# A change to a kernel

A Trainium2 kernel in raw Bass. Each change is traced through the code before it is run; then its result is given, and at the end why.

## The inputs

From the reference program:

~~~python
D_MODEL = 1024
BATCH = 1
SEQ = 256
DEPTH = 2
D_FF = 2816
NORM_EPS = 1e-6
N_BRANCH = 3
RW_HEADS = 8
RW_HEAD_DIM = 64
RW_WIDTH = RW_HEADS * RW_HEAD_DIM
RW_DECAY_RANK = 64
RW_ICL_RANK = 64
RW_VRES_RANK = 32
RW_GATE_RANK = 128
RW_GN_EPS = 64e-5
CV_CHANNELS = 512
CONV_TAPS = 31
CV_LN_EPS = 1e-5
MLA_HEADS = 8
MLA_Q_RANK = 384
MLA_KV_RANK = 256
MLA_NOPE = 64
MLA_ROPE = 32
MLA_QK = MLA_NOPE + MLA_ROPE
MLA_V = 64
ROPE_THETA = 10000.0
Q_BLOCK = 128
RW_COLS = 3 * RW_WIDTH + 2 * RW_DECAY_RANK + 2 * RW_ICL_RANK + RW_GATE_RANK
CV_COLS = 2 * CV_CHANNELS
MLA_COLS = MLA_Q_RANK + MLA_KV_RANK + MLA_ROPE
GATE_COLS = N_BRANCH * D_MODEL
N_IN = RW_COLS + CV_COLS + MLA_COLS + GATE_COLS
kernel_name = 'hybrid_rwkv7_conformer_mla_encoder'
~~~

The reference program's inputs, by name, type and shape:

~~~text
x: float32 [1, 256, 1024]
positions: int32 [1, 256]
norm_ffn1: float32 [2, 1024]
ffn1_w1: float32 [2, 1024, 2816]
ffn1_w3: float32 [2, 1024, 2816]
ffn1_w2: float32 [2, 2816, 1024]
norm_mix: float32 [2, 1024]
w_in: float32 [2, 1024, 6688]
rw_mu: float32 [2, 1920]
rw_w0: float32 [2, 2, 512]
rw_w_up: float32 [2, 2, 64, 512]
rw_a0: float32 [2, 2, 512]
rw_a_up: float32 [2, 2, 64, 512]
rw_g_up: float32 [2, 128, 512]
rw_k_k: float32 [2, 512]
rw_k_a: float32 [2, 512]
rw_r_k: float32 [2, 8, 64]
rw_v0: float32 [1, 512]
rw_v_down: float32 [1, 1024, 32]
rw_v_up: float32 [1, 32, 512]
rw_gn_g: float32 [2, 512]
rw_gn_b: float32 [2, 512]
rw_w_branch: float32 [2, 512, 1024]
cv_dw_w: float32 [2, 31, 512]
cv_dw_b: float32 [2, 512]
cv_ln_g: float32 [2, 512]
cv_ln_b: float32 [2, 512]
cv_w_branch: float32 [2, 512, 1024]
mla_q_norm: float32 [2, 384]
mla_w_uq: float32 [2, 384, 768]
mla_kv_norm: float32 [2, 256]
mla_w_ukv: float32 [2, 256, 1024]
mla_qk_q_g: float32 [2, 96]
mla_qk_k_g: float32 [2, 96]
mla_w_branch: float32 [2, 512, 1024]
w_o: float32 [2, 1024, 1024]
norm_ffn2: float32 [2, 1024]
ffn2_w1: float32 [2, 1024, 2816]
ffn2_w3: float32 [2, 1024, 2816]
ffn2_w2: float32 [2, 2816, 1024]
~~~

## The kernel

This version passes the check below. Parts that the changes do not touch are left out, as marked.

~~~python
import numpy as np
from contextlib import ExitStack
import concourse.bass as bass
import concourse.mybir as mybir
F = mybir.dt.float32
R = mybir.dt.float32r
BF = mybir.dt.bfloat16
ALU = mybir.AluOpType
ACT = mybir.ActivationFunctionType
AX = mybir.AxisListType
P = 128
D = 1024
S = 256
DEPTH = 2
FF = 2816
KC = D // P
NFF = FF // P
NT = S // P
# ... lines 19 to 23 left out
RC = RW // P
# ... lines 25 to 45 left out
RAW, HL = 3, 3
# ... lines 47 to 53 left out
BRANCH_ORDER = (2, 1, 0)
# ... lines 55 to 123 left out
                lev[:, d, n - 1] = two(m)
    masks = np.concatenate([v.reshape(P, -1) for v in (tm, m1, lev)], 1).astype(np.float32)
    sc = np.ones((P, 2, S))
    sc[:, 0, ::C] = 0
    sc[:, 1, C - 1::C] = 0
    put("scan", sc)
    freq = 10000.0 ** (-np.arange(0, ROPE, 2) / ROPE)
    f = np.zeros((P, 1))
    f[:, 0] = np.tile(freq, 2 * P // ROPE)
    put("freq", f)
    put("eps", np.tile(np.array([NORM_EPS, GN_EPS, LN_EPS, 0.0]), (P, 1)))
    return c, masks
PIECES = KC
PAIRS = RC
FILL_A = {"latent squares": 12, "latents normed": 24, "squares": 20, "inverse": 10, "turned": 12, "scored": 20}
for _p in range(PAIRS):
    FILL_A.update({("pair", _p): 8, ("turned pair", _p): 6, ("mixed pair", _p): 9 + _p % 2})
FILL_R = {"key sums": 6, "decay": 8, "nu": 5, "values": 13}
for _d in range(2):
    FILL_R.update({("kr", _d): (14, 4)[_d], ("tk", _d): (4, 6)[_d], ("pairs", _d, 0): (5, 12)[_d],
                   ("pairs", _d, 1): (6, 14)[_d], ("x", _d): (4, 20)[_d], ("o", _d): (3, 16)[_d]})
    FILL_R.update({("state", _d, i): n for i, n in enumerate(((2, 4, 4), (10, 8, 6))[_d])})
# ... lines 146 to 151 stand in the diff
        self.pieces, self.done = 0, 0
    def at(self, point, lag=0):
        assert self.points.pop(0) == point, point
        self.pieces += self.plan[point]
        while self.done < self.pieces // self.unit - lag:
            next(self.work)
            self.done += 1
    def finish(self):
        assert not self.points
        while self.done < self.pieces // self.unit:
            next(self.work)
            self.done += 1
class Steps:
    def __init__(self, sem, name, known):
        self.sem, self.name, self.known = sem, name, known
        self.now, self.n, self.layer = {}, 0, 0
    def mark(self, key):
        self.n += 1
        assert key not in self.now, key
        self.now[key] = self.n
        return self.sem, 1
    def at(self, key):
        if self.known is None:
            return self.sem, 1
        total, values = self.known[self.name]
        return self.sem, self.layer * total + values[key]
    def counted(self):
        return self.n, self.now
def program(nc, x, pos, stream, vecs, cst_in, msk_in, lora, wuq_in, wukv_in, out, known):
    ctx = ExitStack()
    with ctx:
# ... lines 183 to 199 left out
        gs = sb("gs", [P, 2, S])
# ... lines 201 to 213 left out
        banks = ctx.enter_context(nc.psum_tensor("banks", [P, 8, 512], F))
        bank = [banks[:, i, :] for i in range(8)]
# ... lines 216 to 230 left out
        merged = view(4 * Q1, KC, S)
# ... lines 232 to 289 left out
        def cc(name, n, at=0, rows=P):
# ... lines 291 to 308 left out
        tile_used = sem("tile_used")
# ... lines 310 to 319 left out
        vec = Steps(sem("vector_step"), "vec", known)
        act = Steps(sem("scalar_step"), "act", known)
        ten = Steps(sem("tensor_step"), "ten", known)
        poo = Steps(sem("pool_step"), "poo", known)
# ... lines 324 to 327 left out
        def layers(eng):
            loop = eng.Fori(0, DEPTH)
            L = loop.__enter__()
            for steps in (vec, act, ten, poo):
# ... lines 332 to 349 left out
                sp.wait_ge(vec.sem, 1 if known is None else (DEPTH - 1) * known["vec"][0] +
                           known["vec"][1][("residual", 1, m)])
# ... lines 352 to 354 left out
        def _(pool):
# ... lines 356 to 358 left out
            def first_norm(base):
                for c in range(1, KC - 1):
# ... lines 361 to 364 left out
                    nc.gpsimd.tensor_tensor(fsq[:, 0, :], fsq[:, 0, :], fsq[:, c, :], ALU.add).then_inc(first_sums, 1)
            def norm(i):
                for c in range(1, KC - 1):
                    pool.wait_ge(*act.at(("squares", i, c)))
                    if c > 1:
                        pool.wait_ge(*poo.at(("sums", i, c - 1)))
                    settled(pool)
                    nc.gpsimd.tensor_tensor(fsq[:, 0, :], fsq[:, 0, :], fsq[:, c, :], ALU.add)\
                        .then_inc(*poo.mark(("sums", i, c)))
# ... lines 374 to 376 left out
            pool.wait_ge(*vec.at(("g lo", 0, 2)))
# ... lines 378 to 385 left out
            for c in range(KC):
                nc.gpsimd.tensor_tensor(fsq[:, c, :], xT[:, c, :], rstd[:, 1, :], ALU.mult)\
                    .then_inc(*poo.mark(("x normed", c)))
            pool.wait_ge(*vec.at(("h lo", KC - 1)))
            settled(pool)
            nc.gpsimd.memset(upad[:, :, 0:HALF], 0.0).then_inc(*poo.mark("pad left"))
            nc.gpsimd.memset(upad[:, :, HALF + S:], 0.0).then_inc(*poo.mark("pad right"))
            pool.wait_ge(*act.at("cv mean"))
            settled(pool)
            for c in range(RC):
                nc.gpsimd.tensor_tensor(cvo[:, c, :], cvo[:, c, :], cv_st[:, 0, :], ALU.subtract)\
                    .then_inc(*poo.mark(("cv centred", c)))
            pool.wait_ge(*vec.at("cv inverse"))
            pool.wait_ge(*act.at("cv squares"))
            pool.wait_ge(*poo.at(("cv centred", RC - 1)))
            settled(pool)
            for c in range(RC):
                nc.gpsimd.tensor_tensor(cvo[:, c, :], cvo[:, c, :], cv_st[:, 1, :], ALU.mult)\
                    .then_inc(*poo.mark(("cv normed", c)))
            for c in range(RC):
                pool.wait_ge(*act.at(("cv weighted", c)))
                settled(pool)
                nc.gpsimd.tensor_tensor(cvo[:, c, :], cvo[:, c, :], cv_sq[:, c, :], ALU.mult)\
                    .then_inc(*poo.mark(("cv act", c)))
            for c in range(RC):
                pool.wait_ge(*act.at(("u hi", 1, c)))
                pool.wait_ge(*poo.at(("cv act", c)))
                settled(pool)
                nc.gpsimd.tensor_tensor(c_lo[:, c, :], cvo[:, c, :], c_hi[:, c, :].bitcast(F), ALU.subtract)\
                    .then_inc(*poo.mark(("u", 1, c)))
            norm(2)
            pool.wait_ge(*vec.at(("hx lo", 2, KC - 1)))
# ... lines 418 to 426 left out
        def _(pe):
            TE = nc.tensor
            def products(o, wh, wl, hi, lo, first, last, **kw):
                TE.matmul(o, wh, hi, start=first, stop=False, **kw)
                TE.matmul(o, wh, lo, start=False, stop=False, **kw)
                return TE.matmul(o, wl, hi, start=False, stop=last, **kw)
            def col_tile(n, slot, o, hi, lo):
                pe.wait_ge(lo_ready, n + 1 + RAW)
                for k in range(KC):
                    last = products(o, whi[:, slot, k * P:(k + 1) * P], wlo[:, slot, k * P:(k + 1) * P],
                                    hi[:, k, :], lo[:, k, :], k == 0, k == KC - 1)
                last.then_inc(tile_used, 1)
            def first_tiles(part, hi, lo, tiles):
                for n, _, _, _ in tiles:
                    pe.wait_ge(lo_ready, n + 1 + RAW)
                for k in range(KC):
                    pe.wait_ge(*part(k))
                    for n, slot, o, clear in tiles:
                        last = products(o, whi[:, slot, k * P:(k + 1) * P], wlo[:, slot, k * P:(k + 1) * P],
                                        hi[:, k, :], lo[:, k, :], k == 0 and clear, k == KC - 1,
# ... lines 447 to 454 left out
            def norm(i):
# ... lines 456 to 459 left out
                else:
                    pe.wait_ge(*act.at(("squares", i, KC - 1)))
                    pe.wait_ge(*poo.at(("sums", i, KC - 2)))
# ... lines 463 to 465 left out
            def ffn(f, tile0):
                t0 = L * TILES + tile0
                first_tiles((lambda k: (first_lo, L * KC + (k + 1))) if f == 0 else (lambda k: vec.at(("hx lo", 2, k))),
# ... lines 469 to 478 left out
                for b in range(KC * NFF):
# ... lines 480 to 483 left out
                    if m == 0:
                        pe.wait_ge(*vec.at(("g lo", f, j)))
# ... lines 486 to 496 left out
            first_tiles(lambda k: vec.at(("hx lo", 1, k)), hx_hi, hx_lo,
# ... lines 498 to 502 left out
            def tile_pieces(n, o):
                pe.wait_ge(lo_ready, L * TILES + n + 1 + RAW)
                for k in range(KC):
                    if n == T_CV:
                        pe.wait_ge(*vec.at(("h lo", k)))
                    last = products(o, whi[:, n % HL, k * P:(k + 1) * P], wlo[:, n % HL, k * P:(k + 1) * P],
                                    h_hi[:, k, :], h_lo[:, k, :], k == 0, k == KC - 1)
                    if k == KC - 1:
                        last.then_inc(tile_used, 1)
                    yield
            def fill_a():
                for n in range(T_CV, T_BR):
                    if n < T_RW:
                        c, e = (n - T_CV) // 2, (n - T_CV) % 2
                        if c >= 2 and e == 0:
                            pe.wait_ge(*vec.at(("glu", c - 2)))
                        yield from tile_pieces(n, bank[6 + c % 2][:, e * S:(e + 1) * S])
                    else:
                        i = n - T_RW
                        if i < 2:
                            pe.wait_ge(*vec.at(("glu", RC - 2 + i)))
                        else:
                            pe.wait_ge(*act.at(("column", n - 2)))
# ... lines 526 to 534 stand in the diff
                        if late:
                            pe.wait_ge(*vec.at(("merge", BRANCH_ORDER[back // KC], back % KC)))
                            yield from tile_pieces(gates + e, bank[bank0 + (c + e) % nb][:, S:2 * S])
                    pe.wait_ge(lo_ready, L * TILES + y + 1 + RAW)
                    for e in range(2):
# ... lines 540 to 548 stand in the diff
                            if e == 1 and k == RC - 1:
                                last.then_inc(tile_used, 1)
                            yield
                    if not late:
                        for e in range(2):
                            yield from tile_pieces(gates + e, bank[bank0 + (c + e) % nb][:, S:2 * S])
            def fill_r():
                pe.wait_ge(*act.at(("column", T_VD - 1)))
# ... lines 557 to 563 stand in the diff
            fa.at("latent squares")
            pe.wait_ge(*act.at("latent squares"))
            for a, b, o in ((0, QC, 0), (QC, QC + KVC, S)):
                for c in range(a, b):
                    m = TE.matmul(bank[0][:, o:o + S], cc("ones", P), sq_lat[:, c, :], start=c == a, stop=c == b - 1)
            m.then_inc(*ten.mark("latent norms"))
            fa.at("latents normed")
            pe.wait_ge(*vec.at("latents normed"))
            pe.wait_ge(uk_in, L * 32 + 32)
            for j in range(PAIRS):
                for c in range(KVC):
                    m = TE.matmul(bank[2 + j // 2][:, (j % 2) * S:(j % 2 + 1) * S], wukv[:, c, j * P:(j + 1) * P],
                                  lat[:, QC + c, :], start=c == 0, stop=c == KVC - 1)
                if j % 2:
                    m.then_inc(*ten.mark(("k", j // 2)))
            for j in range(2):
                for c in range(QC):
                    m = TE.matmul(bank[0][:, j * S:(j + 1) * S], wuq[:, c, RW + j * P:RW + (j + 1) * P], lat[:, c, :],
                                  start=c == 0, stop=c == QC - 1)
            m.then_inc(*ten.mark("q rotary"))
            for j in range(PAIRS):
                for c in range(QC):
                    m = TE.matmul(bank[4 + j // 2][:, (j % 2) * S:(j % 2 + 1) * S], wuq[:, c, j * P:(j + 1) * P],
# ... lines 587 to 592 left out
            m.then_inc(*ten.mark("k turned"))
# ... lines 594 to 598 left out
            fa.at("squares")
# ... lines 600 to 611 left out
            fa.at("inverse")
# ... lines 613 to 634 left out
            m.then_inc(*ten.mark("q turned"))
# ... lines 636 to 640 left out
            fa.at("turned")
# ... lines 642 to 676 left out
            fa.at("scored")
            for p in range(PAIRS):
                if p + 1 < PAIRS:
                    scores(p + 1)
                fa.at(("pair", p))
                turn(p)
                fa.at(("turned pair", p))
                mix(p)
                fa.at(("mixed pair", p))
# ... lines 686 to 710 left out
            for d in range(2):
# ... lines 712 to 765 left out
                for q in QUADS:
# ... lines 767 to 769 left out
                    order = [(*m, t, e) for t in range(NT) for i in range(2) for m in members(q)[i::2]
                             for e in range(2)]
                    for x, h, r, j, t, e in order:
# ... lines 773 to 775 left out
                    for x, h, r, j, t, e in order:
# ... lines 777 to 780 left out
                    for x, h, r, j, t, e in order:
# ... lines 782 to 786 left out
                    m.then_inc(*ten.mark(("turned pairs", d, q)))
# ... lines 788 to 867 left out
                if d == 0:
                    pe.wait_ge(*act.at(("sw", 1)))
                    lora(1, 1, (2, 5))
                    pe.wait_ge(*vec.at(("conv", *CONV_TAPS[-1][::-1])))
# ... lines 872 to 929 left out
            pe.wait_ge(*vec.at(("merge", 0, KC - 3)))
            first_tiles(lambda k: vec.at(("m lo", k)), m_hi, m_lo,
                        [(L * TILES + T_WO + e, (T_WO + e) % HL, bank[4 + e][:, 0:S], True) for e in range(2)])
            for c in range(2, KC):
                pe.wait_ge(*vec.at(("x mixed", c - 4) if c >= 4 else ("merge", 0, KC - 4 + c)))
# ... lines 935 to 943 left out
        def _(sc):
            SE = nc.scalar
            def hi(L, m):
                sc.wait_ge(raw_in[m % RAW], (L * (TILES // RAW) + (m // RAW + 1)) * 16)
                sc.wait_ge(tile_used, L * TILES + (m + 1))
                SE.copy(whi[:, m % HL, :], raw[:, m % RAW, :]).then_inc(hi_ready, 1)
# ... lines 950 to 953 left out
            for m in range(HL):
                hi(0, m)
            for c in range(KC):
                SE.activation(fsq[:, c, :], xT[:, c, :], ACT.Square).then_inc(first_squares, 1)
            SE.preload_act_table(ACT.Sigmoid)
            loop, L = layers(sc)
            def used(n):
                sc.wait_ge(tile_used, L * TILES + n + 1 + HL)
            def chunk(i, c):
# ... lines 963 to 968 left out
                sc.wait_ge(*vec.at(("residual", 0, c) if i == 1 else ("x mixed", c)))
                SE.mul(hx_hi[:, c, :], xT[:, c, :], vv("norm_mix" if i == 1 else "norm_ffn2", c))\
                    .then_inc(*act.mark(("hx hi", i, c)))
                SE.activation(fsq[:, c, :], xT[:, c, :], ACT.Square).then_inc(*act.mark(("squares", i, c)))
            def root(i):
# ... lines 974 to 977 left out
                SE.preload_act_table(ACT.Sigmoid)
            def ffn(f, tile0):
                def sig(j):
                    sc.wait_ge(*vec.at(("ab", f, j)))
                    SE.activation(g_s[:, j % 2, :], ab[:, j % 3, 0, :], ACT.Sigmoid).then_inc(*act.mark(("sig", f, j)))
                def g_round(j):
                    sc.wait_ge(*vec.at(("glu", f, j)))
                    SE.copy(gg[:, j, 0, :], g_f[:, j % 2, :]).then_inc(*act.mark(("g hi", f, j)))
                for j in range(NFF):
                    hi(L, tile0 + 2 * j + HL)
                    if j > 1:
                        sig(j - 1)
                    hi(L, tile0 + 2 * j + 1 + HL)
# ... lines 991 to 997 left out
                for n in range(NFF):
                    hi(L, tile0 + 2 * NFF + n + HL)
                    if n in DOWN_ENDS:
                        chunk(1 if f == 0 else 0, DOWN_ENDS.index(n))
                    if f == 0 and n == ROPE_AT + 11:
# ... lines 1003 to 1006 left out
                        SE.preload_act_table(ACT.Sigmoid)
            def h_round(c):
                sc.wait_ge(*poo.at(("x normed", c)))
                SE.mul(h_hi[:, c, :], fsq[:, c, :], vv("norm_mix", c)).then_inc(*act.mark(("h hi", c)))
            ffn(0, T_FFN1)
            hi(L, T_MLA + HL)
            root(1)
            hi(L, T_MLA + 1 + HL)
            hi(L, T_MLA + 2 + HL)
            for a, b in ((0, 2), (2, 5), (5, KC)):
                for c in range(a, b):
                    h_round(c)
                hi(L, T_MLA + (3 if a == 0 else 4 if a == 2 else 5) + HL)
            def fill_a():
                for n in range(T_CV, T_BR):
                    src = bank[6 + (n - T_RW) % 2]
                    used(n)
                    if n < T_RW:
                        if (n - T_CV) % 2:
                            c = (n - T_CV) // 2
                            if c >= 2:
                                sc.wait_ge(*vec.at(("glu", c - 2)))
                            SE.activation(gs[:, c % 2, :], bank[6 + c % 2][:, S:2 * S], ACT.Sigmoid)\
                                .then_inc(*act.mark(("column", n)))
                    elif n < T_VD:
                        i = n - T_RW
                        sc.wait_ge(*(vec.at(("mixed", i - 4) if i >= 4 else "pp edges")))
                        SE.copy(pp[:, i % 4, 1:S + 1], src[:, 0:S])
                        SE.mul(pt[:, i % 4, :], src[:, 0:S], mus[:, 0, i:i + 1]).then_inc(*act.mark(("column", n)))
                    else:
                        sc.wait_ge(*vec.at(("mixed", N_RW - 1)))
                        SE.copy(wag[0:32, 3, :], src[0:32, 0:S]).then_inc(*act.mark(("column", n)))
                    hi(L, n + HL)
                    yield
            def branch_tiles(order, b, bank0, nb):
# ... lines 1042 to 1047 stand in the diff
                    yield
                    for e in range(2):
                        back = KC * order + c + e - 2
                        if back >= 0:
                            sc.wait_ge(*vec.at(("merge", BRANCH_ORDER[back // KC], back % KC)))
                        else:
                            sc.wait_ge(*vec.at(("glu", RC + back)))
                        used(n + 2 if order == 2 else n + 1 + e)
                        SE.activation(gs[:, e, :], bank[bank0 + (c + e) % nb][:, S:2 * S], ACT.Sigmoid)\
                            .then_inc(*act.mark(("gate", b, c + e)))
                        if order < 2 or e == 1:
                            hi(L, n + 1 + e + HL)
                        if order == 2 and c + e >= 2:
                            m_round(c + e - 2)
                        yield
            def m_round(c):
                sc.wait_ge(*vec.at(("merge", 0, c)))
                SE.copy(m_hi[:, c, :], merged[:, c, :]).then_inc(*act.mark(("m hi", c)))
            def fill_r():
                yield from branch_tiles(0, 2, 6, 2)
                yield from branch_tiles(1, 1, 6, 2)
            fa = Filling(FILL_A, fill_a(), PIECES)
            fr = Filling(FILL_R, fill_r(), PIECES)
# ... lines 1071 to 1074 left out
            fa.at("latent squares")
# ... lines 1076 to 1079 left out
            fa.at("latents normed")
# ... lines 1081 to 1095 left out
            for t in range(NT):
                sc.wait_ge(*ten.at(("v", t)))
                SE.copy(vm[:, t, :], bank[1 + t][:, :]).then_inc(*act.mark(("v", t)))
            SE.preload_act_table(ACT.Sqrt)
            fa.at("squares")
            sc.wait_ge(*ten.at("sums"))
            SE.activation(rn8[0:2 * SUMS, 0, :], bank[0][0:2 * SUMS, 0:S], ACT.Sqrt, bias=cc("eps", 1, 0, 2 * SUMS),
                          scale=1.0 / QK).then_inc(*act.mark("rms"))
            SE.preload_act_table(ACT.Exp)
            fa.at("inverse")
            fa.at("turned")
            def exps(p):
                sc.wait_ge(*ten.at(("scores", p)))
                sc.wait_ge(*vec.at(("max", p)))
                if p >= 2:
                    sc.wait_ge(*ten.at(("probT", p - 2, 1)))
                for i in range(2 * NT):
                    e, t = i // NT, i % NT
                    SE.activation(prob[p % 2][:, e, t, :], bank[e][:, t * S:(t + 1) * S], ACT.Exp,
                                  bias=mx[:, p % 2, i:i + 1], scale=SCALE, accum_out=mx[:, p % 2, 4 + i:5 + i])\
                        .then_inc(*act.mark(("exp", p, i)))
            def u_round(j):
# ... lines 1118 to 1142 stand in the diff
            SE.preload_act_table(ACT.Sqrt)
            sc.wait_ge(*ten.at("key sums"))
            SE.activation(rn_rw[0:H, 0, :], bank[4][0:H, 0:S], ACT.Sqrt).then_inc(*act.mark("key rms"))
            SE.preload_act_table(ACT.Sigmoid)
            fr.at("key sums")
            def sw(d, two_banks):
                sc.wait_ge(*ten.at(("lora", d, 0)))
                for c in range(RC):
                    m = SE.activation(tA[:, c, :], bank[two_banks[c // 2]][:, (c % 2) * S:(c % 2 + 1) * S], ACT.Sigmoid,
                                      bias=vv("w0", d * RC + c))
                m.then_inc(*act.mark(("sw", d)))
            def icl(d, two_banks):
                sc.wait_ge(*ten.at(("lora", d, 1)))
                for c in range(RC):
                    m = SE.activation(tB[:, c, :], bank[two_banks[c // 2]][:, (c % 2) * S:(c % 2 + 1) * S], ACT.Sigmoid,
                                      bias=vv("a0", d * RC + c))
                m.then_inc(*act.mark(("icl", d)))
            def exps_of(d):
                SE.preload_act_table(ACT.Exp)
                sc.wait_ge(*vec.at(("before", d)))
                SE.activation(tD, tD, ACT.Exp, scale=-DECAY).then_inc(*act.mark(("wx", d)))
                SE.activation(tA, tC_, ACT.Exp, scale=-DECAY).then_inc(*act.mark(("w", d)))
# ... lines 1165 to 1171 left out
            for d in range(2):
                if d == 0:
# ... lines 1174 to 1177 left out
                    for c in range(RC):
                        m = SE.activation(nu[:, c, :], bank[4 + c // 2][:, (c % 2) * S:(c % 2 + 1) * S], ACT.Sigmoid,
                                          bias=vv("v0", c))
                    m.then_inc(*act.mark("nu"))
                    SE.activation(wag[:, 2, :], wag[:, 2, :], ACT.Sigmoid).then_inc(*act.mark("wag gate"))
                    fr.at("nu")
                if d == 0:
                    exps_of(0)
                    ends(0)
                    SE.preload_act_table(ACT.Sigmoid)
# ... lines 1188 to 1198 left out
                if d:
                    for c in range(RC):
                        sc.wait_ge(*poo.at(("cv normed", c)))
                        SE.activation(cv_sq[:, c, :], cvo[:, c, :], ACT.Sigmoid, bias=vv("ln_b", c), scale=vv("ln_g", c))\
# ... lines 1203 to 1208 left out
                if d:
                    for c in range(RC):
                        sc.wait_ge(*poo.at(("cv act", c)))
                        SE.copy(c_hi[:, c, :], cvo[:, c, :]).then_inc(*act.mark(("u hi", 1, c)))
# ... lines 1213 to 1235 left out
                if d == 0:
                    sc.wait_ge(*poo.at(("cv centred", RC - 1)))
                    SE.activation(cv_sq, cvo, ACT.Square).then_inc(*act.mark("cv squares"))
                fr.at(("state", d, 2))
                if d == 0:
# ... lines 1241 to 1245 left out
                    SE.preload_act_table(ACT.Sigmoid)
# ... lines 1247 to 1253 left out
            SE.preload_act_table(ACT.Sigmoid)
            fr.at("gn sums")
            used(T_BR + RC + KC - 1)
            for c in range(RC):
                sc.wait_ge(*vec.at(("rw out", c)))
                SE.copy(u_hi[:, c, :], osum[:, c, :]).then_inc(*act.mark(("u hi", 0, c)))
# ... lines 1260 to 1263 left out
            for c in range(KC):
                hi(L, T_WO + c + HL)
                chunk(2, c)
            ffn(1, T_FFN2)
            for n in range(T_END, TILES):
                hi(L, n + HL)
            loop.__exit__(None, None, None)
        @block.vector
        def _(ve):
            V = nc.vector
            TT, TS, STT = V.tensor_tensor, V.tensor_scalar, V.scalar_tensor_tensor
            def lo(L, m):
                ve.wait_ge(hi_ready, L * TILES + (m + 1))
                TT(wlo[:, m % HL, :], raw[:, m % RAW, :], whi[:, m % HL, :].bitcast(F), ALU.subtract)\
                    .then_inc(lo_ready, 1)
            for i in range(RAW):
                V.memset(gs[:, 0, i:i + 1], 0.0).then_inc(lo_ready, 1)
# ... lines 1281 to 1286 left out
            for m in range(HL):
                lo(0, m)
# ... lines 1289 to 1291 left out
            TS(mus[:, 0, :], mu, -1.0, 1.0, ALU.mult, ALU.add)
            TS(mus[:, 1, :], mu, 0.5, None, ALU.mult)
            def used(n):
                ve.wait_ge(tile_used, L * TILES + n + 1 + HL)
            def hx_rest(i, c):
# ... lines 1297 to 1300 left out
                else:
                    ve.wait_ge(*act.at(("hx hi", i, c)))
                m = STT(hx_lo[:, c, :], xT[:, c, :], vv(w, c), hx_hi[:, c, :].bitcast(F), ALU.mult, ALU.subtract)
                m.then_inc(*((first_lo, 1) if i == 0 else vec.mark(("hx lo", i, c))))
# ... lines 1305 to 1308 left out
            def angles():
# ... lines 1310 to 1319 left out
                yield
                last()
                step(V.tensor_scalar(ang[:, 0, :], ang[:, 2, :], cc("freq", 1), None, ALU.mult))
                yield
                last()
                step(V.tensor_scalar(ang[:, 3, :], ang[:, 0, :], 1.0 / (2 * np.pi), MAGIC, ALU.mult, ALU.add))
                yield
                last()
                step(V.tensor_scalar(ang[:, 3, :], ang[:, 3, :], MAGIC, None, ALU.subtract))
                yield
                for part in TWO_PI:
                    last()
                    step(V.tensor_scalar(ang[:, 2, :], ang[:, 3, :], -part, None, ALU.mult))
                    yield
                    last()
                    step(V.tensor_tensor(ang[:, 0, :], ang[:, 0, :], ang[:, 2, :], ALU.add))
                    yield
                last()
                step(V.tensor_scalar(ang[:, 1, :], ang[:, 0, :], float(np.pi / 2), None, ALU.add))
                yield
                last()
                step(V.tensor_scalar(ang[:, 3, :], ang[:, 1, :], float(np.pi), float(-2 * np.pi), ALU.is_gt, ALU.mult))
                yield
                last()
                step(V.tensor_tensor(ang[:, 1, :], ang[:, 1, :], ang[:, 3, :], ALU.add))
                yield
# ... lines 1346 to 1348 left out
                yield
            def ffn(f, tile0):
                def scaled(j):
                    used(tile0 + 2 * j + 1)
# ... lines 1353 to 1359 left out
                def g_rest(j):
                    ve.wait_ge(*act.at(("g hi", f, j)))
                    TT(gg[:, j, 1, :], g_f[:, j % 2, :], gg[:, j, 0, :].bitcast(F), ALU.subtract)\
                        .then_inc(*vec.mark(("g lo", f, j)))
                for j in range(NFF):
                    if j > 1:
                        scaled(j - 1)
                    lo(L, tile0 + 2 * j + HL)
                    if j > 1:
                        glu(j - 1)
                    lo(L, tile0 + 2 * j + 1 + HL)
# ... lines 1371 to 1380 left out
                for n in range(NFF):
                    c = DOWN_ENDS.index(n) if n in DOWN_ENDS else None
                    if c is not None:
                        if ((c + 1) * NFF) % KC:
                            ve.wait_ge(*ten.at(("down", f, c)))
                        else:
                            used(tile0 + 2 * NFF + n)
                        STT(xT[:, c, :], bank[6 + c % 2][:, 0:S], 0.5, xT[:, c, :], ALU.mult, ALU.add)\
                            .then_inc(*vec.mark(("half residual", f, c)))
                        ve.wait_ge(*vec.at(("half residual", f, c)))
                        STT(xT[:, c, :], bank[6 + c % 2][:, S:2 * S], 0.5, xT[:, c, :], ALU.mult, ALU.add)\
                            .then_inc(*vec.mark(("residual", f, c)))
                    lo(L, tile0 + 2 * NFF + n + HL)
# ... lines 1394 to 1399 left out
            def latent(i):
                used(T_MLA + i)
                TT(lat[:, i, :] if i < QC + KVC else rope_in, bank[i][:, 0:S], rstd[:, 1, :], ALU.mult)\
                    .then_inc(*vec.mark(("latent", i)))
            def h_rest(c):
                ve.wait_ge(*act.at(("h hi", c)))
                STT(h_lo[:, c, :], fsq[:, c, :], vv("norm_mix", c), h_hi[:, c, :].bitcast(F), ALU.mult, ALU.subtract)\
                    .then_inc(*vec.mark(("h lo", c)))
            ffn(0, T_FFN1)
            lo(L, T_MLA + HL)
            root(1)
            lo(L, T_MLA + 1 + HL)
            latent(0)
            latent(1)
            lo(L, T_MLA + 2 + HL)
            latent(2)
            for i, a, b in ((3, 0, 2), (4, 2, 5), (5, 5, KC)):
                for c in range(a, b):
                    h_rest(c)
                lo(L, T_MLA + i + HL)
# ... lines 1420 to 1422 left out
            def shift_mix(i):
                g, c = i // 4, i % 4
                dst = (r_, k_, v_, wag)[g]
                ve.wait_ge(*act.at(("column", T_RW + i)))
                ve.wait_ge(*vec.at("pp edges"))
                TT(nb[:, c, :], pp[:, c, 0:S], pp[:, c, 2:S + 2], ALU.add).then_inc(*vec.mark(("sum", i)))
                ve.wait_ge(*vec.at(("sum", i)))
                STT(dst[:, c, :], nb[:, c, :], mus[:, 1, i:i + 1], pt[:, c, :], ALU.mult, ALU.add)\
                    .then_inc(*vec.mark(("mixed", i)))
            def fill_a():
                for n in range(T_CV, T_BR):
                    if T_RW <= n < T_VD:
                        shift_mix(n - T_RW)
                    lo(L, n + HL)
                    if n < T_RW and (n - T_CV) % 2:
                        c = (n - T_CV) // 2
                        ve.wait_ge(*act.at(("column", n)))
                        ve.wait_ge(*poo.at("pad right"))
                        TT(upad[:, RC - 1 - c, HALF:HALF + S], gs[:, c % 2, :], bank[6 + c % 2][:, 0:S], ALU.mult)\
                            .then_inc(*vec.mark(("glu", c)))
                    if n >= T_RW:
                        conv(2)
                    yield
            def branch_tiles(order, b, bank0, nb):
# ... lines 1447 to 1452 stand in the diff
                    yield
                    for e in range(2):
                        ve.wait_ge(*act.at(("gate", b, c + e)))
                        y = bank[bank0 + (c + e) % nb][:, 0:S]
                        if order == 0:
                            if c + e == 0:
                                ve.wait_ge(*vec.at(("mixed", N_RW - 1)))
                            TT(merged[:, c + e, :], gs[:, e, :], y, ALU.mult).then_inc(*vec.mark(("merge", b, c + e)))
                        else:
                            TT(gs[:, e, :], gs[:, e, :], y, ALU.mult).then_inc(*vec.mark(("gated", b, c + e)))
                            ve.wait_ge(*vec.at(("gated", b, c + e)))
                            TT(merged[:, c + e, :], merged[:, c + e, :], gs[:, e, :], ALU.add)\
                                .then_inc(*vec.mark(("merge", b, c + e)))
                        if order < 2 or e == 1:
                            lo(L, n + 1 + e + HL)
                        if order == 2 and c + e >= 2:
                            m_rest(c + e - 2)
                        yield
            def fill_r():
                yield from branch_tiles(0, 2, 6, 2)
                yield from branch_tiles(1, 1, 6, 2)
            def m_rest(c):
                ve.wait_ge(*act.at(("m hi", c)))
                TT(m_lo[:, c, :], merged[:, c, :], m_hi[:, c, :].bitcast(F), ALU.subtract)\
                    .then_inc(*vec.mark(("m lo", c)))
            taps = list(CONV_TAPS)
            def conv(count):
                for t, c in [taps.pop(0) for _ in range(min(count, len(taps)))]:
                    src = upad[:, RC - 1 - c, t:t + S]
                    if t == 0:
                        ve.wait_ge(*vec.at(("glu", c)))
                        m = TS(cvo[:, c, :], src, vv("cv_w", c * TAPS), vv("cv_b", c), ALU.mult, ALU.add)
                    else:
                        ve.wait_ge(*vec.at(("conv", c, t - 1)))
                        m = STT(cvo[:, c, :], src, vv("cv_w", c * TAPS + t), cvo[:, c, :], ALU.mult, ALU.add)
                    m.then_inc(*vec.mark(("conv", c, t)))
            fa = Filling(FILL_A, fill_a(), PIECES)
            fr = Filling(FILL_R, fill_r(), PIECES)
            fa.at("latent squares")
# ... lines 1492 to 1499 left out
            fa.at("latents normed")
# ... lines 1501 to 1505 left out
            conv(16)
            ve.wait_ge(*ten.at("k turned"))
# ... lines 1508 to 1510 left out
            TT(kr0, kr0, krt, ALU.add).then_inc(*vec.mark("k rotated"))
            fa.at("squares")
            conv(8)
            ve.wait_ge(*act.at("rms"))
            V.reciprocal(rn8[0:2 * SUMS, 0, :], rn8[0:2 * SUMS, 0, :]).then_inc(*vec.mark("inverse"))
            fa.at("inverse")
            conv(4)
# ... lines 1518 to 1528 left out
            ve.wait_ge(*ten.at("q turned"))
# ... lines 1530 to 1532 left out
            TT(qr, qr, qrt, ALU.add).then_inc(*vec.mark("q rotated"))
            for g in range(2):
                ve.wait_ge(*ten.at(("q spread", g)))
                STT(qn[:, 2 * g:2 * g + 2, :], qn[:, 2 * g:2 * g + 2, :], vv("qk_q_n"), pairs(2 - 2 * g),
                    ALU.mult, ALU.mult).then_inc(*vec.mark(("q normed", g)))
            fa.at("turned")
            def pair_max(p):
                ve.wait_ge(*ten.at(("scores", p)))
                if p >= 2:
                    ve.wait_ge(*vec.at(("prob", p - 2)))
                V.reduce_max(mx[:, p % 2, 0:4], banks[:, 0:2, :].rearrange("p e (t k) -> p (e t) k", t=NT), AX.X)\
                    .then_inc(*vec.mark(("rawmax", p)))
                ve.wait_ge(*vec.at(("rawmax", p)))
                TS(mx[:, p % 2, 0:4], mx[:, p % 2, 0:4], -SCALE, None, ALU.mult).then_inc(*vec.mark(("max", p)))
            def pair_probs(p):
                ve.wait_ge(*act.at(("exp", p, 3)))
                V.reciprocal(mx[:, p % 2, 4:8], mx[:, p % 2, 4:8]).then_inc(*vec.mark(("invsum", p)))
                ve.wait_ge(*vec.at(("invsum", p)))
                a = prob[p % 2].rearrange("p e t k -> p (e t) k")
                TT(a, a, mx[:, p % 2, 4:8].unsqueeze(2).broadcast_to([P, 4, S]), ALU.mult).then_inc(*vec.mark(("prob", p)))
            def u_rest(j):
                ve.wait_ge(*act.at(("u hi", 2, j)))
                TT(u_lo[:, j, :], bank[4 + j % 2][:, 0:S], u_hi[:, j, :].bitcast(F), ALU.subtract)\
                    .then_inc(*vec.mark(("u", 2, j)))
# ... lines 1557 to 1573 stand in the diff
            TS(rn_rw[0:H, 0, :], rn_rw[0:H, 0, :], 1e-12, None, ALU.max).then_inc(*vec.mark("key floor"))
            ve.wait_ge(*vec.at("key floor"))
            V.reciprocal(rn_rw[0:H, 0, :], rn_rw[0:H, 0, :]).then_inc(*vec.mark("key inverse"))
            fr.at("key sums")
            kr_kk = kr[:, :, :, 0, :].rearrange("p c t (e n) -> p (c t) e n", e=2)[:, :, ::-1, :]
            by_chunks = lambda a: a.rearrange("p c (t e n) -> p (c t) e n", e=2, t=NT)
            kr_r = kr[:, :, :, 1, :]
            by_tile = lambda a: a.rearrange("p c (t q) -> p c t q", t=NT)
            def decays(d):
                ve.wait_ge(*act.at(("sw", d)))
                for c in range(RC):
                    m_, s_, o_ = cc("scan", S, d * S), tA[:, c, :], tC_[:, c, :]
                    if d:
                        m_, s_, o_ = (a[:, ::-1] for a in (m_, s_, o_))
                    m = V.tensor_tensor_scan(o_, m_, s_, 0.0, ALU.mult, ALU.add)
                m.then_inc(*vec.mark(("scan", d)))
                ve.wait_ge(*vec.at(("scan", d)))
                TT(tD, tC_, tA, ALU.subtract).then_inc(*vec.mark(("before", d)))
            def products_kk(d):
                ve.wait_ge(*act.at(("wx", d)))
                TT(kr_kk, by_chunks(kk), by_chunks(tD), ALU.mult).then_inc(*vec.mark(("kr kk", d)))
            def kdir(d):
                return kk if d else kds
            def rates(d):
# ... lines 1598 to 1601 left out
                for c in range(RC):
                    m = TS(kt[:, c, :], tB[:, c, :], -1.0, vv("k_a", c), ALU.add, ALU.mult)
                m.then_inc(*vec.mark(("ka", d)))
            def keys(d):
# ... lines 1606 to 1608 left out
                STT(kdir(d), kt, 1.0, k_, ALU.add, ALU.mult).then_inc(*vec.mark(("kdir", d)))
# ... lines 1610 to 1613 left out
            for d in range(2):
                if d == 0:
# ... lines 1616 to 1627 left out
                    STT(v_, v_diff, vv("keep"), v_, ALU.mult, ALU.add).then_inc(*vec.mark("values"))
# ... lines 1629 to 1648 left out
                for q in QUADS:
# ... lines 1650 to 1656 left out
                    ve.wait_ge(*ten.at(("turned pairs", d, q)))
# ... lines 1658 to 1669 left out
                    TT(mn4, mn4, one.unsqueeze(1).unsqueeze(1).broadcast_to([P, 2, 4 * NT, C]), ALU.add)\
                        .then_inc(*vec.mark(("mn", d, q, 0)))
                    fr.at(("pairs", d, q))
                for lv in range(1, LEVELS):
# ... lines 1674 to 1680 left out
                    if d == 0:
                        conv(4)
                    elif lv == 1:
                        TT(v_diff, v_, vfirst[:, :, :], ALU.subtract).then_inc(*vec.mark("first difference"))
                    elif lv == 2:
                        ve.wait_ge(*vec.at("first difference"))
                        STT(vfirst[:, :, :], v_diff, vv("first"), vfirst[:, :, :], ALU.mult, ALU.add)\
                            .then_inc(*vec.mark("first values"))
                    elif lv == 3:
                        TT(kds, kds, kk, ALU.add).then_inc(*vec.mark("kds"))
# ... lines 1691 to 1700 left out
                if d == 0:
                    conv(len(taps))
                fr.at(("x", d))
                if d == 0:
                    ve.wait_ge(*vec.at(("conv", *CONV_TAPS[-1][::-1])))
                for q in QUADS:
# ... lines 1707 to 1714 left out
                    else:
                        TT(w, w, half(1), ALU.add).then_inc(*vec.mark(("o", d, q)))
# ... lines 1717 to 1741 left out
                for g in range(2):
                    o = osum[:, 2 * g:2 * g + 2, a:z]
                    m = TT(o, o, bank[2 + g][:, :].rearrange("p (j t) -> p j t", j=2)[:, :, a:z], ALU.add)
# ... lines 1745 to 1767 left out
            for i in range(RC + 3):
# ... lines 1769 to 1772 left out
                if 0 <= i - 1 < RC:
                    c = i - 1
                    ve.wait_ge(*vec.at(("gn normed", c)))
                    STT(osum[:, c, :], osum[:, c, :], vv("gn_b", c), tC_[:, c, :], ALU.add, ALU.add)\
# ... lines 1777 to 1783 left out
                if i >= 3:
                    c = i - 3
                    ve.wait_ge(*act.at(("u hi", 0, c)))
# ... lines 1787 to 1793 left out
            for c in range(KC):
                used(T_WO + c)
                TT(xT[:, c, :], xT[:, c, :], bank[4 + c % 4][:, 0:S], ALU.add).then_inc(*vec.mark(("x mixed", c)))
                if c:
                    hx_rest(2, c - 1)
                lo(L, T_WO + c + HL)
            hx_rest(2, KC - 1)
            ffn(1, T_FFN2)
            for n in range(T_END, TILES):
                lo(L, n + HL)
            loop.__exit__(None, None, None)
    return {s.name: s.counted() for s in (vec, act, ten, poo)}
def laid_out(inputs):
# ... lines 1807 to 1815 left out
    for l in range(DEPTH):
        r = max(l - 1, 0)
        T = stream[l * TILES:(l + 1) * TILES]
        for f_, t0 in (("ffn1", T_FFN1), ("ffn2", T_FFN2)):
            w1, w3, w2 = (a[f"{f_}_{w}"][l] for w in ("w1", "w3", "w2"))
            for j in range(NFF):
                T[t0 + 2 * j], T[t0 + 2 * j + 1] = col(w1, j * P), col(w3, j * P)
            down = w2.reshape(NFF, P, KC, P).transpose(2, 0, 1, 3).reshape(NFF, KC, P, P)
            T[t0 + 2 * NFF:t0 + 3 * NFF] = down.transpose(0, 2, 1, 3).reshape(NFF, P, D)
        w_in = a["w_in"][l]
        for i in range(N_RW):
            T[T_RW + i] = col(w_in, i * P)
        vd = np.zeros((D, P), f)
        vd[:, :32] = a["rw_v_down"][r]
        T[T_VD] = col(vd, 0)
        m0 = RW_COLS + CV_COLS
        for i in range(QC + KVC):
            T[T_MLA + i] = col(w_in, m0 + i * P)
        T[T_MLA + QC + KVC] = col(np.tile(w_in[:, m0 + QR + KVR:m0 + MLA_COLS], (1, P // ROPE)), 0)
        for c in range(RC):
            T[T_CV + 2 * c] = col(w_in, RW_COLS + c * P)
            T[T_CV + 2 * c + 1] = col(w_in, RW_COLS + CV + c * P)
        for order, b in enumerate(BRANCH_ORDER):
            t0 = T_BR + order * (RC + KC)
# ... lines 1840 to 1846 stand in the diff
        for c in range(KC):
            T[T_WO + c] = col(a["w_o"][l], c * P)
        def put(name, v, at=0):
            v = v.reshape(-1, P).T if v.size % P == 0 else np.pad(v, (0, P - v.size))[:, None]
            vecs[l, :, VEC[name] + at:VEC[name] + at + v.shape[1]] = v
        for name in ("norm_ffn1", "norm_mix", "norm_ffn2"):
            put(name, a[name][l])
        put("mu", a["rw_mu"][l])
        for d in range(2):
            put("w0", a["rw_w0"][l, d], d * RC)
            put("a0", a["rw_a0"][l, d], d * RC)
            lora[l, d * HD:(d + 1) * HD, 0:RW] = a["rw_w_up"][l, d]
            lora[l, d * HD:(d + 1) * HD, RW:2 * RW] = a["rw_a_up"][l, d]
        for name, src in (("k_k", "rw_k_k"), ("k_a", "rw_k_a"), ("gn_g", "rw_gn_g"), ("gn_b", "rw_gn_b"),
                          ("cv_b", "cv_dw_b"), ("ln_g", "cv_ln_g"), ("ln_b", "cv_ln_b"), ("q_norm", "mla_q_norm"),
                          ("kv_norm", "mla_kv_norm")):
            put(name, a[src][l])
        for name, src in (("qk_q", "mla_qk_q_g"), ("qk_k", "mla_qk_k_g")):
            put(name + "_n", np.tile(a[src][l][:NOPE], P // NOPE))
            put(name + "_r", np.tile(a[src][l][NOPE:], P // ROPE))
        put("r_k", a["rw_r_k"][l].reshape(-1))
        put("v0", a["rw_v0"][r])
        vecs[l, :, VEC["cv_w"]:VEC["cv_w"] + RC * TAPS] = \
# ... lines 1870 to 1899 left out
~~~

## The check

Each version is built for the chip and then run in the instruction-level simulator with its race detector on. The run must end, and the outputs must be finite and agree with the reference within bounds. A version can fail by a data race, a semaphore race, a deadlock, NaN or inf, wrong values, a read of memory that it has not written, or a refusal by the build. The simulator fills memory that was never written with NaN and refuses most reads of bytes that still belong to an earlier tile.

## Change 1, to the kernel above

~~~diff
--- before.py
+++ after.py
@@ -146,6 +146,8 @@
 FILL_R.update({"sums over": 8, "gn sums": 10})
 assert sum(FILL_A.values()) == PIECES * (T_BR - T_CV)
 assert sum(FILL_R.values()) == PIECES * 2 * (RC + KC)
+def gates_first(order, c):
+    return order == 2 or (order == 1 and c == 0)
 class Filling:
     def __init__(self, plan, work, unit):
         self.plan, self.work, self.unit, self.points = plan, work, unit, list(plan)
@@ -526,9 +528,9 @@
                         yield from tile_pieces(n, bank[6 + i % 2][:, 0:S])
             def branch_pieces(order, b, bank0, nb, hi, lo):
                 t0 = T_BR + order * (RC + KC)
-                late = order == 2
                 for c in range(0, KC, 2):
                     n = t0 + 3 * (c // 2)
+                    late = gates_first(order, c)
                     y, gates = (n + 2, n) if late else (n, n + 1)
                     for e in range(2):
                         back = KC * order + c + e - nb
@@ -540,9 +542,11 @@
                         back = KC * order + c + e - nb
                         if back >= 0 and not late:
                             pe.wait_ge(*vec.at(("merge", BRANCH_ORDER[back // KC], back % KC)))
+                        if late and order == 1:
+                            pe.wait_ge(*act.at(("gate", b, c + e)))
                         for k in range(RC):
                             if late and c + e == 0:
-                                pe.wait_ge(*vec.at(("u", b, k)))
+                                pe.wait_ge(*(vec if b == 0 else poo).at(("u", b, k)))
                             w = slice((RC * e + k) * P, (RC * e + k + 1) * P)
                             last = products(bank[bank0 + (c + e) % nb][:, 0:S], whi[:, y % HL, w], wlo[:, y % HL, w],
                                             hi[:, k, :], lo[:, k, :], k == 0, k == RC - 1)
@@ -557,7 +561,6 @@
                 pe.wait_ge(*act.at(("column", T_VD)))
                 pe.wait_ge(*vec.at(("u", 2, RC - 1)))
                 yield from branch_pieces(0, 2, 6, 2, u_hi, u_lo)
-                pe.wait_ge(*poo.at(("u", 1, RC - 1)))
                 yield from branch_pieces(1, 1, 6, 2, c_hi, c_lo)
             fa = Filling(FILL_A, fill_a(), 1)
             fr = Filling(FILL_R, fill_r(), 1)
@@ -1042,6 +1045,17 @@
                 t0 = T_BR + order * (RC + KC)
                 for c in range(0, KC, 2):
                     n = t0 + 3 * (c // 2)
+                    if order == 1 and c == 0:
+                        for e in range(2):
+                            sc.wait_ge(*vec.at(("merge", BRANCH_ORDER[0], KC - 2 + e)))
+                            used(n + e)
+                            SE.activation(gs[:, e, :], bank[bank0 + e][:, S:2 * S], ACT.Sigmoid)\
+                                .then_inc(*act.mark(("gate", b, e)))
+                            hi(L, n + e + HL)
+                            yield
+                        hi(L, n + 2 + HL)
+                        yield
+                        continue
                     hi(L, n + HL)
                     if order == 2:
                         hi(L, n + 1 + HL)
@@ -1118,25 +1132,25 @@
                 sc.wait_ge(*ten.at(("attended", j)))
                 SE.copy(u_hi[:, j, :], bank[4 + j % 2][:, 0:S]).then_inc(*act.mark(("u hi", 2, j)))
             exps(0)
-            fa.at("scored", 1)
+            fa.at("scored")
             for p in range(PAIRS):
                 if p + 1 < PAIRS:
                     exps(p + 1)
-                fa.at(("pair", p), 1)
+                fa.at(("pair", p))
                 if p >= 2:
                     sc.wait_ge(*ten.at(("attended", p - 2)))
                 for e in range(2):
                     sc.wait_ge(*ten.at(("probT", p, e)))
                     SE.copy(probT[p % 2][:, e, :, :], bank[2 + e][:, :].rearrange("p (b t) -> p b t", b=2))\
                         .then_inc(*act.mark(("probT", p, e)))
-                fa.at(("turned pair", p), 1)
+                fa.at(("turned pair", p))
                 if p == PAIRS - 1:
                     for c in range(RC):
                         sc.wait_ge(*vec.at(("mixed", RC + c)))
                         m = SE.activation(tA[:, c, :], k_[:, c, :], ACT.Square, scale=vv("k_k", c))
                     m.then_inc(*act.mark("key squares"))
                 u_round(p)
-                fa.at(("mixed pair", p), 1)
+                fa.at(("mixed pair", p))
             fa.finish()
             sc.wait_ge(*vec.at(("mixed", N_RW - 1)))
             SE.activation(wag[:, 0, :], wag[:, 0, :], ACT.Tanh).then_inc(*act.mark("wag"))
@@ -1447,6 +1461,21 @@
                 t0 = T_BR + order * (RC + KC)
                 for c in range(0, KC, 2):
                     n = t0 + 3 * (c // 2)
+                    if order == 1 and c == 0:
+                        for e in range(2):
+                            lo(L, n + e + HL)
+                            yield
+                        used(n + 2)
+                        for e in range(2):
+                            ve.wait_ge(*act.at(("gate", b, e)))
+                            TT(gs[:, e, :], gs[:, e, :], bank[bank0 + e][:, 0:S], ALU.mult)\
+                                .then_inc(*vec.mark(("gated", b, e)))
+                            ve.wait_ge(*vec.at(("gated", b, e)))
+                            TT(merged[:, e, :], merged[:, e, :], gs[:, e, :], ALU.add)\
+                                .then_inc(*vec.mark(("merge", b, e)))
+                        lo(L, n + 2 + HL)
+                        yield
+                        continue
                     lo(L, n + HL)
                     if order == 2:
                         lo(L, n + 1 + HL)
@@ -1557,17 +1586,17 @@
             conv(6)
             pair_max(0)
             pair_probs(0)
-            fa.at("scored", 1)
+            fa.at("scored")
             for p in range(PAIRS):
                 if p + 1 < PAIRS:
                     pair_max(p + 1)
-                fa.at(("pair", p), 1)
+                conv(4)
+                fa.at(("pair", p))
                 if p + 1 < PAIRS:
                     pair_probs(p + 1)
-                fa.at(("turned pair", p), 1)
+                fa.at(("turned pair", p))
                 u_rest(p)
-                fa.at(("mixed pair", p), 1)
-                conv(4)
+                fa.at(("mixed pair", p))
             fa.finish()
             TT(v_diff, vfirst[:, :, :], v_, ALU.subtract).then_inc(*vec.mark("v difference"))
             ve.wait_ge(*act.at("key rms"))
@@ -1840,7 +1869,7 @@
             w = a[("rw_w_branch", "cv_w_branch", "mla_w_branch")[b]][l]
             for c in range(0, KC, 2):
                 n = t0 + 3 * (c // 2)
-                y, gates = (n + 2, n) if order == 2 else (n, n + 1)
+                y, gates = (n + 2, n) if gates_first(order, c) else (n, n + 1)
                 T[y] = np.concatenate([col(w, c * P), col(w, (c + 1) * P)], 1)
                 for e in range(2):
                     T[gates + e] = col(w_in, m0 + MLA_COLS + b * D + (c + e) * P)
~~~

### Trace

1. The diff, hunk by hunk.
 - `gates_first(order, c)`: new global, true for order 2 and for order 1 at c = 0.
 - PE `branch_pieces`: `late` becomes per pair. For order 1, c = 0, tiles n and n+1 are gates (bank 6/7 columns S:2S) and n+2 is y (columns 0:S). New waits: `act.at(("gate", b, c + e))`, and `poo` for `("u", 1, k)`.
 - PE `fill_r`: drops the blanket `poo.at(("u", 1, RC - 1))`.
 - Scalar and Vector `branch_tiles`: special case for the pair; touches gs, merged, banks 6/7, hi/lo slots.
 - Scalar and Vector attention loops: lag 1 becomes 0; `conv(4)` moves before `("pair", p)`.
 - `laid_out`: tile order follows `gates_first`.

2. Counts. D_MODEL 1024 gives KC = 8; RW = 512 gives RC = 4. FILL_A sums to 98 + 32 + 24 + 38 = 192, which is 8 × 24 tiles. FILL_R sums to 192, which is 8 × 2 × 12. Each new special case yields three times, as the old path did (one plus two). PE still yields 8 per gate tile, and 2 × 4 for y. Both generators stay aligned with the plan.

3. Does the host layout agree with the consumers? For order 1, c = 0 `laid_out` puts gates at n, n+1 and y at n+2. PE uses `y, gates = (n + 2, n)`; Scalar and Vector act on the same numbers. PE issues n, n+1, n+2, so `tile_used` counts in tile order, and slots n%3, (n+1)%3, (n+2)%3 are read in that order. `hi(L, n + e + HL)` waits for exactly `used(n + e)` before overwriting its slot, and `lo` follows `hi_ready`. The weights agree.

4. PSUM banks 6 and 7. Before the first gate, PE waits `("merge", 2, 6)` (back = 8 + 0 − 2), and before the second `("merge", 2, 7)`. Vector's merge read y and came after Scalar's gate read, so each bank is idle. Scalar reads S:2S after `used(n + e)`. Could y, written to 0:S of the same bank, collide with that read? The Trainium skill's PSUM page says a collision goes by bank and quadrant, not by columns. PE waits `act.at(("gate", 1, e))` before the y products of each e, so Scalar's read has ended. Vector reads y only after `used(n + 2)`. At c = 2, y waits `("merge", 1, 0)` and `("merge", 1, 1)`. No overlap in any of the three hand-overs.

5. Does `start` on y destroy the gate sums? The same page says the first matmul clears the bits of the bank and leaves other data; moreover the gate is already consumed by then. The gate group is closed (k = 7) before y opens. Values hold.

6. gs and merged. Scalar rewrites `gs[:, e, :]` after `("merge", 2, 6 + e)`, the last reader. Vector waits the gate, writes gs in place, waits `("gated", 1, e)`, then adds into merged. That wait also covers the older `("merge", 2, e)` increments on Vector's counter. At c = 2 the old Scalar path waits `("merge", 1, e)`, which the special case marks. Each key is marked once per pass. Both operands of the multiply are legal: gs in SBUF, y in PSUM, one PSUM input.

7. Removed pool wait: are c_hi and c_lo ready? The c + e = 0 trip now waits `poo.at(("u", 1, k))` for k = 0..3 before each k. Pool's u waited `("u hi", 1, c)`, so both halves of the operand are ordered. Later e and c follow in PE order. For b = 0 the `vec` choice is kept. The gates read only h_hi/h_lo, which do not depend on u.

8. Lag removal: can Scalar or Vector block on a tile PE has not reached? Cumulative FILL_A: scored 98 (12 chunks); p = 0: 106, 112, 121 (13, 14, 15); p = 1: 129, 135, 145 (16, 16, 18); p = 2: 153, 159, 168 (19, 19, 21); p = 3: 176, 182, 192 (22, 22, 24). At each point the followers need tiles that PE completes by the same-named point. At scored, tile 12 (partial) needs column 10 and lo of chunk 9, both earlier than chunk 11. At `("pair", p)` Scalar has used scores(p+1), which PE issues before its own point, and max(p+1), which Vector issues before its. At `("turned pair", p)` Scalar has already copied probT(p), which mix(p) needs; Vector's `pair_probs(p + 1)` needs exps issued before Scalar's pair point. At `("mixed pair", p)` u_round and u_rest need mix(p), issued earlier. Scalar chunk t ≥ 12 waits the mix of chunk t − 4, already in Vector's order. No cycle shows here; the final point reaches 24 and `finish` has nothing left.

9. Moved `conv(4)`. Taps come from one queue, and chunks 0..7 have made every glu before scored, so the t = 0 wait is met. Later taps wait the preceding tap of their channel. The total at the end of the loop is unchanged. The order in `CONV_TAPS` is left out; for this move any order whose t rises per channel works.

10. Deadlock in FILL_R. Cumulative: tk(1) 88, pairs(1,0) 100, pairs(1,1) 114, x(1) 134. Order 1 begins at piece 96. Pieces 96–103 and 104–111 are gates, 112–119 y. At pairs(1,0) PE needs merge(2,6), Vector chunk 10, done at tk(1) (11 chunks). At pairs(1,1) gate tile 13 needs merge(2,7), chunk 11, done at pairs(1,0). Pieces 112 and 113 need gate(1,0), Scalar chunk 12, which Scalar issues at its own pairs(1,1) point (14 chunks). Is that circular? Chunk 12 needs PE tile 12 and merge(2,6); chunk 13 needs tile 13 and merge(2,7). Neither needs y. A cycle would need Scalar to wait, before that point, for PE work placed after PE's point; both placements are in left-out lines, and nothing printed shows such a wait.

11. The u wait is now at piece 112 instead of 96, so every chain that let `("u hi", 1, c)` be issued before still does. At x(1), y tile 15 needs merge(1,0) and merge(1,1), both in Vector chunk 14 at the same point; chunk 14 needs `used` of tile 14, which PE finishes at piece 119, before tile 15. That closes; the old order also needed chunk 14 at this point for merge(1,1).

12. Weighing. No printed line leaves an access unordered or a value misplaced. The riskiest access is y written into the bank that Scalar reads for the gate, closed by `pe.wait_ge(*act.at(("gate", b, c + e)))`. The residual risk is a hang at pairs(1,1) through the unseen placement of Scalar's point. The forecast is a pass.

Verdict before the run: it passes the check (chance of passing: 77 in 100).

### Result

The version passed the check. It also gave the right result on a Trainium2 chip.

## Why change 1 passed

A near version failed with a data race:

~~~text
PsumBankConflict: PSUM bank conflict (core 0): PE WRITE(banks) and the earlier Activation READ(banks) both use PSUM bank 6, partitions 0-31, and nothing orders them: the earlier instruction is Activation instruction #356 and engine PE is only synchronized with Activation instructions through #355.
Prior Instruction I-10219 : ACT Activation wait:S[tile_used]>=R[Activation_tmp_10216] out=[dt.float32@gs_set:[[512, 128], [1, 256]]] in=[dt.float32@banks_set+3328:[[4096, 128], [1, 256]], 0, 1, 0] func=ActivationFunctionType.Sigmoid  update:S[scalar_step]++1
[cut]
~~~

From that version to this one:

~~~diff
--- before.py
+++ after.py
@@ -543,4 +543,6 @@
                         if back >= 0 and not late:
                             pe.wait_ge(*vec.at(("merge", BRANCH_ORDER[back // KC], back % KC)))
+                        if late and order == 1:
+                            pe.wait_ge(*act.at(("gate", b, c + e)))
                         for k in range(RC):
                             if late and c + e == 0:
~~~

It could most easily have broken at the pair c = 0 of order 1. `y, gates = (n + 2, n) if late else (n, n + 1)` now puts the gate products into columns `S:2 * S` of banks 6 and 7 first. The y products go into columns `0:S` of the same banks right after, while Scalar's Sigmoid may still be reading the gates. `pe.wait_ge(*act.at(("gate", b, c + e)))` holds y back until that read has signalled completion.

The near version differs only by that wait. Its message names Activation #356, a Sigmoid reading `banks_set+3328`. Bank 6 starts at 6 × 512 = 3072, so this is column 256, the gate half for e = 0. The message as printed here, cut short, does not show the PE instruction; it is likely the first y product of that bank. PE was synchronized only through #355, one instruction short, and the `poo` wait on `("u", 1, k)` says nothing about the gate.

The deciding rule stands in the message and on the Trainium skill's PSUM page: a bank shared by two engines conflicts by bank and quadrant, even on disjoint columns. That page measures such a PE write against a ScalarE read as a hardware error. The near version on a chip: not run.

The trace in hindsight. The forecast was right. Step 4 decided it: the same bank in different columns, closed by the gate wait, which is the pair the near version's message reports.

Step 8 has one false statement: "Scalar chunk t ≥ 12 waits the mix of chunk t − 4". Chunk 23 (T_VD) waits `("mixed", N_RW - 1)`; with N_RW = 15 that is the mix of chunk 22. Vector issues that mix by its `("mixed pair", 3)` point at the latest, in order before its chunk 23, so the conclusion stands.

The sums recount: 192 in both plans, and 88, 100, 114, 134 in FILL_R. Step 9 rested on the left-out CONV_TAPS, step 10 on left-out placements of the filling points. The pass settles both doubts for this version, the hang at pairs(1,1) included.

To carry over. When a change reorders matmuls so that one now writes a PSUM bank and quadrant whose other columns another engine still reads, look for a wait by the tensor engine that covers that read's completion, not merely the operands or an earlier use of the bank.
